# A sweep of matmul operand placements, with scratch operands and scratch PSUM, inserted between the first FFN and the first mixer

A Trainium2 kernel in Tile, reviewed for correctness before it was run.

## The reference

~~~python
import math
import jax, jax.numpy as jnp
from jax import lax
import numpy as np
D_MODEL = 1024
BATCH = 1
SEQ = 256
DEPTH = 2
MEM_LEN = 256
N_MEM_HEADS = 4
MEM_HEAD_DIM = D_MODEL // N_MEM_HEADS
D_FF = 2816
MIX_WIDTH = D_MODEL
GROUP_WIDTH = MIX_WIDTH // 4
MLSTM_HEADS = 4
MLSTM_HEAD_DIM = GROUP_WIDTH // MLSTM_HEADS
MLSTM_CHUNK = 64
CONV_WIDTH = 4
POOL_GROUPS = 4
POOL_WINDOWS = (2, 4, 8, 16)
POOL_GROUP_DIM = GROUP_WIDTH // POOL_GROUPS
DIL_HEADS = 4
DIL_HEAD_DIM = GROUP_WIDTH // DIL_HEADS
DIL_PATTERNS = ((128, 1), (512, 4), (2048, 16))
DIFF_HEADS = 4
DIFF_HEAD_DIM = GROUP_WIDTH // DIFF_HEADS
DIFF_QK_HALF = DIFF_HEAD_DIM // 2
ATTN_BLOCK = 128
T5_BUCKETS = 32
T5_MAX_DIST = 2048
N_BIAS_HEADS = DIL_HEADS + DIFF_HEADS
IN_WIDTHS = (GROUP_WIDTH, GROUP_WIDTH, GROUP_WIDTH, GROUP_WIDTH, MLSTM_HEADS, MLSTM_HEADS,
             GROUP_WIDTH,
             GROUP_WIDTH, GROUP_WIDTH, GROUP_WIDTH,
             GROUP_WIDTH, GROUP_WIDTH, GROUP_WIDTH)
IN_WIDTH = sum(IN_WIDTHS)
RMS_EPS = 1e-6
SUBLN_EPS = 1e-5
kernel_name = "hybrid_parallel_groups_mlstm_pool_dilated_diff"
def _rms_norm(x, g, eps=RMS_EPS):
    xf = x.astype(jnp.float32)
    y = xf * lax.rsqrt(jnp.mean(xf * xf, axis=-1, keepdims=True) + eps)
    return (y * g.astype(jnp.float32)).astype(x.dtype)
def _swiglu(u, w_gate, w_up, w_down):
    return (jax.nn.silu(u @ w_gate) * (u @ w_up)) @ w_down
def _split_cols(z, widths):
    out, off = [], 0
    for w in widths:
        out.append(z[..., off:off + w])
        off += w
    return out
def _t5_bucket(dist):
    max_exact = T5_BUCKETS // 2
    d = jnp.maximum(dist, 1).astype(jnp.float32)
    large = max_exact + (jnp.log(d / max_exact) / math.log(T5_MAX_DIST / max_exact)
                         * (T5_BUCKETS - max_exact)).astype(jnp.int32)
    large = jnp.minimum(large, T5_BUCKETS - 1)
    return jnp.where(dist < max_exact, dist, large)
def _causal_conv(u, w, b):
    K, S = w.shape[0], u.shape[1]
    up = jnp.pad(u, ((0, 0), (K - 1, 0), (0, 0)))
    out = b
    for j in range(K):
        out = out + up[:, j:j + S] * w[j]
    return out
def _mlstm(q, k, v, o, ig, fg, conv_w, conv_b, gate_b, norm_g):
    B, S, _ = q.shape
    H, dh, L = MLSTM_HEADS, MLSTM_HEAD_DIM, MLSTM_CHUNK
    f32 = jnp.float32
    qk = jax.nn.silu(_causal_conv(jnp.concatenate([q, k], axis=-1), conv_w, conv_b))
    q, k = qk[..., :GROUP_WIDTH], qk[..., GROUP_WIDTH:]
    nc = S // L
    def to_chunks(t):
        return t.astype(f32).reshape(B, nc, L, H, dh).transpose(1, 0, 3, 2, 4)
    def gate_chunks(t):
        return t.reshape(B, nc, L, H).transpose(1, 0, 3, 2)
    qc, kc, vc = to_chunks(q), to_chunks(k) * (dh ** -0.5), to_chunks(v)
    gb = gate_b.astype(f32)
    igc = gate_chunks(ig.astype(f32) + gb[:H])
    lfc = gate_chunks(jax.nn.log_sigmoid(fg.astype(f32) + gb[H:]))
    causal = jnp.tril(jnp.ones((L, L), dtype=bool))
    def step(carry, xs):
        C, n, m = carry
        qq, kk, vv, ii, lf = xs
        b = jnp.cumsum(lf, axis=-1)
        dmat = b[..., :, None] - b[..., None, :] + ii[..., None, :]
        dmat = jnp.where(causal, dmat, -jnp.inf)
        inter_log = b + m[..., None]
        m_t = jnp.maximum(inter_log, jnp.max(dmat, axis=-1))
        inter_w = jnp.exp(inter_log - m_t)
        sc = jnp.einsum('bhtd,bhsd->bhts', qq, kk) * jnp.exp(dmat - m_t[..., None])
        num = inter_w[..., None] * jnp.einsum('bhtd,bhde->bhte', qq, C) \
            + jnp.einsum('bhts,bhse->bhte', sc, vv)
        den = inter_w * jnp.einsum('bhtd,bhd->bht', qq, n) + jnp.sum(sc, axis=-1)
        hh = num / jnp.maximum(jnp.abs(den), jnp.exp(-m_t))[..., None]
        b_last = b[..., -1]
        m_new = m_t[..., -1]
        w_s = jnp.exp(b_last[..., None] - b + ii - m_new[..., None])
        carry_w = jnp.exp(b_last + m - m_new)
        C_new = carry_w[..., None, None] * C + jnp.einsum('bhs,bhsd,bhse->bhde', w_s, kk, vv)
        n_new = carry_w[..., None] * n + jnp.einsum('bhs,bhsd->bhd', w_s, kk)
        return (C_new, n_new, m_new), hh
    init = (jnp.zeros((B, H, dh, dh), f32), jnp.zeros((B, H, dh), f32), jnp.zeros((B, H), f32))
    _, hc = lax.scan(step, init, (qc, kc, vc, igc, lfc))
    hs = hc.transpose(1, 0, 3, 2, 4).reshape(B, S, H, dh)
    mu = jnp.mean(hs, axis=-1, keepdims=True)
    var = jnp.mean(jnp.square(hs - mu), axis=-1, keepdims=True)
    hn = (hs - mu) * lax.rsqrt(var + RMS_EPS) * norm_g.astype(f32).reshape(H, dh)
    y = hn.reshape(B, S, H * dh) * jax.nn.sigmoid(o.astype(f32))
    return y.astype(o.dtype)
def _multiscale_pool(u, w_grp, scale):
    B, S, _ = u.shape
    G, c = POOL_GROUPS, POOL_GROUP_DIM
    f32 = jnp.float32
    ug = u.astype(f32).reshape(B, S, G, c)
    cs = jnp.pad(jnp.cumsum(ug, axis=1), ((0, 0), (1, 0), (0, 0), (0, 0)))
    t = jnp.arange(S)[:, None]
    win = jnp.array(POOL_WINDOWS, dtype=jnp.int32)[None, :]
    lo = jnp.maximum(t + 1 - win, 0)
    g = jnp.arange(G)[None, :]
    total = cs[:, 1:] - cs[:, lo, g]
    mean = total / jnp.minimum(t + 1, win).astype(f32)[None, :, :, None]
    y = jnp.einsum('bsgc,gcd->bsgd', mean - ug, w_grp.astype(f32))
    return (y.reshape(B, S, G * c) * scale.astype(f32)).astype(u.dtype)
def _dilated_branch(q, k, v, bias, dil, n_back):
    B, S, H, dh = q.shape
    f32 = jnp.float32
    L = S // dil
    blk = n_back
    nb = -(-L // blk)
    Lp = nb * blk
    def to_blocks(t):
        t = t.reshape(B, L, dil, H, dh).transpose(0, 2, 3, 1, 4)
        t = jnp.pad(t, ((0, 0), (0, 0), (0, 0), (0, Lp - L), (0, 0)))
        return t.reshape(B, dil, H, nb, blk, dh)
    def with_prev(t):
        prev = jnp.pad(t, ((0, 0), (0, 0), (0, 0), (1, 0), (0, 0), (0, 0)))[:, :, :, :nb]
        return jnp.concatenate([prev, t], axis=4)
    qb = to_blocks(q)
    kb = with_prev(to_blocks(k))
    vb = with_prev(to_blocks(v)).astype(f32)
    s = jnp.einsum('brhnqc,brhnkc->brhnqk', qb, kb).astype(f32) * (dh ** -0.5)
    qi = jnp.arange(blk)[:, None]
    kj = jnp.arange(2 * blk)[None, :]
    delta = qi + blk - kj
    key_idx = jnp.arange(nb)[:, None, None] * blk - blk + kj[None]
    valid = ((delta >= 0) & (delta <= n_back))[None] & (key_idx >= 0)
    s = s + bias[:, jnp.clip(delta, 0, n_back)][None, None, :, None]
    s = jnp.where(valid[None, None, None], s, -jnp.inf)
    m = jnp.max(s, axis=-1, keepdims=True)
    p = jnp.exp(s - m)
    l = jnp.sum(p, axis=-1)
    o = jnp.einsum('brhnqk,brhnkc->brhnqc', p, vb) / l[..., None]
    lse = m[..., 0] + jnp.log(l)
    o = o.reshape(B, dil, H, Lp, dh)[:, :, :, :L].transpose(0, 3, 1, 2, 4).reshape(B, S, H, dh)
    lse = lse.reshape(B, dil, H, Lp)[:, :, :, :L].transpose(0, 3, 1, 2).reshape(B, S, H)
    return o, lse
def _dilated_attention(q, k, v, dil_biases):
    B, S, H, dh = q.shape
    outs, lses = [], []
    for (w, d), b in zip(DIL_PATTERNS, dil_biases):
        o, lse = _dilated_branch(q, k, v, b, d, w // d)
        outs.append(o)
        lses.append(lse)
    wts = jax.nn.softmax(jnp.stack(lses), axis=0)
    o = jnp.sum(wts[..., None] * jnp.stack(outs), axis=0)
    return o.reshape(B, S, H * dh).astype(q.dtype)
def _diff_attention(q, k, v, lam_vecs, subln_g, bias_by_dist, lam_init):
    B, S, H, dv = q.shape
    dk = DIFF_QK_HALF
    f32 = jnp.float32
    scale = dk ** -0.5
    lv = lam_vecs.astype(f32)
    lam = jnp.exp(jnp.sum(lv[0] * lv[1])) - jnp.exp(jnp.sum(lv[2] * lv[3])) + lam_init
    kh = k.transpose(0, 2, 1, 3)
    k1, k2 = kh[..., :dk], kh[..., dk:]
    vh = v.transpose(0, 2, 1, 3).astype(f32)
    nq = S // ATTN_BLOCK
    qb = q.transpose(0, 2, 1, 3).reshape(B, H, nq, ATTN_BLOCK, 2 * dk).transpose(2, 0, 1, 3, 4)
    key_pos = jnp.arange(S)
    def block(args):
        qblk, start = args
        dist = start + jnp.arange(ATTN_BLOCK)[:, None] - key_pos[None, :]
        causal = dist >= 0
        bias = bias_by_dist[:, jnp.clip(dist, 0, S - 1)]
        def attn_map(qq, kk):
            s = jnp.einsum('bhqd,bhkd->bhqk', qq, kk).astype(f32) * scale + bias
            return jax.nn.softmax(jnp.where(causal, s, -jnp.inf), axis=-1)
        a = attn_map(qblk[..., :dk], k1) - lam * attn_map(qblk[..., dk:], k2)
        return jnp.einsum('bhqk,bhkd->bhqd', a, vh)
    o = lax.map(block, (qb, jnp.arange(nq) * ATTN_BLOCK))
    o = o.transpose(1, 0, 3, 2, 4).reshape(B, S, H, dv)
    o = o * lax.rsqrt(jnp.mean(o * o, axis=-1, keepdims=True) + SUBLN_EPS) * subln_g.astype(f32)
    o = o * (1.0 - lam_init)
    return o.reshape(B, S, H * dv).astype(q.dtype)
def _hybrid_mixer(u, w_in, w_out, conv_w, conv_b, gate_b, mlstm_g, pool_w, pool_scale,
                  dil_biases, lam_vecs, subln_g, diff_bias, lam_init):
    B, S, _ = u.shape
    z = u @ w_in
    qa, ka, va, oa, ia, fa, pb, qc, kc, vc, qd, kd, vd = _split_cols(z, IN_WIDTHS)
    ya = _mlstm(qa, ka, va, oa, ia, fa, conv_w, conv_b, gate_b, mlstm_g)
    yb = _multiscale_pool(pb, pool_w, pool_scale)
    yc = _dilated_attention(qc.reshape(B, S, DIL_HEADS, DIL_HEAD_DIM),
                            kc.reshape(B, S, DIL_HEADS, DIL_HEAD_DIM),
                            vc.reshape(B, S, DIL_HEADS, DIL_HEAD_DIM), dil_biases)
    yd = _diff_attention(qd.reshape(B, S, DIFF_HEADS, DIFF_HEAD_DIM),
                         kd.reshape(B, S, DIFF_HEADS, DIFF_HEAD_DIM),
                         vd.reshape(B, S, DIFF_HEADS, DIFF_HEAD_DIM),
                         lam_vecs, subln_g, diff_bias, lam_init)
    y = jnp.concatenate([ya, yb, yc, yd], axis=-1)
    return y @ w_out
def _cross_attention(u, mem_n, wq, wkv, wo):
    B, S, D = u.shape
    M = mem_n.shape[1]
    q = (u @ wq).reshape(B, S, N_MEM_HEADS, MEM_HEAD_DIM)
    kv = mem_n @ wkv
    k = kv[..., :D].reshape(B, M, N_MEM_HEADS, MEM_HEAD_DIM)
    v = kv[..., D:].reshape(B, M, N_MEM_HEADS, MEM_HEAD_DIM)
    s = jnp.einsum('bshd,bmhd->bhsm', q, k).astype(jnp.float32) * (MEM_HEAD_DIM ** -0.5)
    p = jax.nn.softmax(s, axis=-1)
    o = jnp.einsum('bhsm,bmhd->bshd', p, v.astype(jnp.float32)).astype(u.dtype)
    return o.reshape(B, S, D) @ wo
def setup_inputs(seed: int = 0) -> dict:
    key = jax.random.key(seed)
    keys = jax.random.split(key, 40)
    counter = [0]
    f32 = jnp.float32
    Lr, D, F = DEPTH, D_MODEL, D_FF
    def next_key():
        kk = keys[counter[0]]
        counter[0] += 1
        return kk
    def nrm(shape, scale):
        return jax.random.normal(next_key(), shape, f32) * scale
    def gain(shape):
        return 1.0 + 0.05 * jax.random.normal(next_key(), shape, f32)
    fgate_init = jnp.broadcast_to(jnp.linspace(3.0, 6.0, MLSTM_HEADS, dtype=f32), (Lr, MLSTM_HEADS))
    return {
        "x": nrm((BATCH, SEQ, D), 1.0),
        "mem": nrm((BATCH, MEM_LEN, D), 1.0),
        "t5_bias": nrm((T5_BUCKETS, N_BIAS_HEADS), 0.5),
        "ffn1_norm": gain((Lr, D)),
        "ffn1_w_gate": nrm((Lr, D, F), D ** -0.5),
        "ffn1_w_up": nrm((Lr, D, F), D ** -0.5),
        "ffn1_w_down": nrm((Lr, F, D), F ** -0.5),
        "mix_norm": gain((Lr, D)),
        "w_in": nrm((Lr, D, IN_WIDTH), D ** -0.5),
        "mlstm_conv_w": nrm((Lr, CONV_WIDTH, 2 * GROUP_WIDTH), CONV_WIDTH ** -0.5),
        "mlstm_conv_b": nrm((Lr, 2 * GROUP_WIDTH), 0.02),
        "mlstm_gate_b": jnp.concatenate([nrm((Lr, MLSTM_HEADS), 0.1),
                                         fgate_init + nrm((Lr, MLSTM_HEADS), 0.1)], axis=-1),
        "mlstm_norm": gain((Lr, GROUP_WIDTH)),
        "pool_w": nrm((Lr, POOL_GROUPS, POOL_GROUP_DIM, POOL_GROUP_DIM), POOL_GROUP_DIM ** -0.5),
        "pool_scale": gain((Lr, GROUP_WIDTH)),
        "diff_lambda": nrm((Lr, 4, DIFF_QK_HALF), 0.1),
        "diff_subln": gain((Lr, DIFF_HEAD_DIM)),
        "w_out": nrm((Lr, MIX_WIDTH, D), MIX_WIDTH ** -0.5),
        "xattn_norm": gain((Lr, D)),
        "mem_norm": gain((Lr, D)),
        "xattn_wq": nrm((Lr, D, D), D ** -0.5),
        "xattn_wkv": nrm((Lr, D, 2 * D), D ** -0.5),
        "xattn_wo": nrm((Lr, D, D), D ** -0.5),
        "ffn2_norm": gain((Lr, D)),
        "ffn2_w_gate": nrm((Lr, D, F), D ** -0.5),
        "ffn2_w_up": nrm((Lr, D, F), D ** -0.5),
        "ffn2_w_down": nrm((Lr, F, D), F ** -0.5),
        "final_norm": gain((D,)),
    }
def reference(x, mem, t5_bias, ffn1_norm, ffn1_w_gate, ffn1_w_up, ffn1_w_down, mix_norm, w_in,
              mlstm_conv_w, mlstm_conv_b, mlstm_gate_b, mlstm_norm, pool_w, pool_scale,
              diff_lambda, diff_subln, w_out, xattn_norm, mem_norm, xattn_wq, xattn_wkv, xattn_wo,
              ffn2_norm, ffn2_w_gate, ffn2_w_up, ffn2_w_down, final_norm):
    S = x.shape[1]
    dil_biases = [t5_bias[_t5_bucket(jnp.arange(w // d + 1) * d), :DIL_HEADS].T
                  for (w, d) in DIL_PATTERNS]
    diff_bias = t5_bias[_t5_bucket(jnp.arange(S)), DIL_HEADS:].T
    h = x
    for l in range(DEPTH):
        lam_init = 0.8 - 0.6 * math.exp(-0.3 * l)
        h = h + 0.5 * _swiglu(_rms_norm(h, ffn1_norm[l]), ffn1_w_gate[l], ffn1_w_up[l], ffn1_w_down[l])
        h = h + _hybrid_mixer(_rms_norm(h, mix_norm[l]), w_in[l], w_out[l],
                              mlstm_conv_w[l], mlstm_conv_b[l], mlstm_gate_b[l], mlstm_norm[l],
                              pool_w[l], pool_scale[l], dil_biases,
                              diff_lambda[l], diff_subln[l], diff_bias, lam_init)
        h = h + _cross_attention(_rms_norm(h, xattn_norm[l]), _rms_norm(mem, mem_norm[l]),
                                 xattn_wq[l], xattn_wkv[l], xattn_wo[l])
        h = h + 0.5 * _swiglu(_rms_norm(h, ffn2_norm[l]), ffn2_w_gate[l], ffn2_w_up[l], ffn2_w_down[l])
    return _rms_norm(h, final_norm)
_drawn_inputs = setup_inputs
def setup_inputs(seed=0):
    import zlib
    import numpy as np
    out = dict(_drawn_inputs(seed))
    spreads = {}
    factors = {'mlstm_conv_b': 7.697,
     'mlstm_norm': 3.524,
     'xattn_norm': 8.0,
     'mem_norm': 6.288,
     'ffn2_norm': 3.642}
    for name, (base, spread) in spreads.items():
        noise = np.random.default_rng([zlib.crc32(name.encode()), seed]).standard_normal(out[name].shape)
        drawn = base * np.exp(spread * noise) if base else spread * noise
        out[name] = __import__('jax').numpy.asarray(drawn.astype(out[name].dtype))
    for name, factor in factors.items():
        out[name] = (out[name] * factor).astype(out[name].dtype)
    return out
~~~

## The kernel before

This version passed the check below.

Parts that the change does not touch are left out, as marked.

~~~python
import math
from contextlib import ExitStack
import numpy as np
import concourse.bass as bass
import concourse.tile as tile
from concourse import mybir
from concourse._compat import with_exitstack
F32 = mybir.dt.float32
F32R = mybir.dt.float32r
BF16 = mybir.dt.bfloat16
AF = mybir.ActivationFunctionType
ALU = mybir.AluOpType
AX = mybir.AxisListType
L = 2
T = 256
D = 1024
KD = D // 128
FF = 2816
NG = FF // 256
KF = FF // 128
GW = 256
PAD_X, PAD_W = 48, 32
EPS = 1e-6
SUB_EPS = 1e-5
NEG = -1e30
SLAB = 1040
SPLIT = 2176
PLACES = {"pair": (1048, 8), "triple": (1080, 24), "moving": (1080, 56), "wide": (1096, 56)}
Z_OFF = {"qa": 0, "ka": 256, "va": 512, "oa": 768, "ia": 1024, "fa": 1028, "pb": 1032,
         "qc": 1288, "kc": 1544, "vc": 1800, "qd": 2056, "kd": 2312, "vd": 2568}
Z_ORDER = ["qa", "ka", "va+ia", "oa+fa", "qd", "kd", "vd", "qc", "kc", "vc", "pb"]
KV_EARLY = ["K0", "K1", "K2", "K3", "V0", "V1", "V2"]
KV_LATE = ["V3"]
OUT_ORDER = [0, 1, 2, 3, 6, 7, 4, 5]
MIX_ORDER = """qa  ka  va+ia cq  oa+fa ck gates  qd  kd rows  vd cols  qc ms0 mem  kc ds0  vc mp0 mp1 ds1  pb ms2 df0
    K0 mp2 mp3 dp0 df1 mout  K1 ds2 dp1  K2 mgain df2  K3 pool ds3 mback  V0 df3 dp2 cs0  V1 dp3 dout cf0 cf1 pout
    V2 dgain cs2""".split()
OUT_HOOKS = {0: ("cp0", "dback"), 1: ("cf2", "cf3"), 2: ("cp2",), 3: ("cout",)}
C_PER_LAYER = 66
C_FFN1, C_MIX, C_XATT, C_MEM, C_FFN2, C_CONVW, C_CONVB, C_MLN, C_POOL, C_SUB = \
    0, 8, 16, 24, 32, 40, 56, 60, 62, 64
C_FINAL = L * C_PER_LAYER
N_CHAN = C_FINAL + 8
def slab_plan():
    plan = []
    for l in range(L):
        for f in ("ffn1", "ffn2"):
            if f == "ffn2":
                plan += [("z:" + u, l, i, 1024) for i in range(2) for u in Z_ORDER[:2]]
                plan += [("z:" + u, l, i, 1040 if "+" in u else 1024) for u in Z_ORDER[2:] for i in range(2)]
                plan += [("kv:" + u, l, i, 1024) for u in KV_EARLY for i in range(2)]
                plan += [("w_out", l, k, 1024) for k in range(KD)]
                plan += [("kv:" + u, l, i, 1024) for u in KV_LATE for i in range(2)]
                plan += [("wq:%d" % hd, l, i, 1024) for i in range(2) for hd in range(2)]
                plan += [("wq:%d" % hd, l, i, 1024) for hd in range(2, 4) for i in range(2)]
                plan += [("wo", l, k, 1024) for k in range(KD)]
            plan += [(f + ":%s:0" % a, l, i, 1024) for i in range(2) for a in "gu"]
            plan += [(f + ":%s:%d" % (a, g), l, i, 1024) for g in range(1, NG) for a in "gu" for i in range(2)]
            plan += [(f + ":dn", l, i, 1024) for i in range(NG * 2)]
    return plan
def kind(u, l, i):
    if "+" in u:
        return "wide"
    if u in ("z:vd", "z:vc") or u.startswith("kv:V"):
        return "moving"
    if u[:2] in ("z:", "kv") or u in ("w_out", "wo") or (u == "ffn2:dn" and l == L - 1 and i >= NG * 3 // 2):
        return "triple"
    return "pair"
def fold(w):
    k, n = w.shape
    return w.reshape(k // 128, 128, n).transpose(1, 0, 2)
def lay_out(inp):
    a = {n: np.asarray(v) for n, v in inp.items()}
    f = np.float32
    parts = []
    cache = {}
    def once(key, fn):
        if key not in cache:
            cache[key] = fn()
        return cache[key]
    def part(u, l, i):
        if u.startswith("ffn"):
            name, kind = u.split(":")[:2]
            if kind in "gu":
                g = int(u.split(":")[2])
                w = once((name, kind, l), lambda: fold(a[name + ("_w_gate" if kind == "g" else "_w_up")][l]))
                return w[:, 4 * i:4 * i + 4, g * 256:g * 256 + 256]
            wd = once((name, "d", l), lambda: np.ascontiguousarray(
                fold(a[name + "_w_down"][l]).reshape(128, KF, 4, 256).transpose(0, 2, 1, 3)).reshape(128, KF * 4, 256))
            return wd[:, 4 * i:4 * i + 4]
        if u.startswith("z:"):
            w = once(("z", l), lambda: fold(a["w_in"][l]))
            cols = [w[:, 4 * i:4 * i + 4, Z_OFF[n]:Z_OFF[n] + (4 if n in ("ia", "fa") else 256)]
                    for n in u[2:].split("+")]
            return np.concatenate(cols, axis=2)
        if u.startswith("kv:"):
            w = once(("kv", l), lambda: fold(a["xattn_wkv"][l]))
            c = int(u[4]) * 256 + (D if u[3] == "V" else 0)
            return w[:, 4 * i:4 * i + 4, c:c + 256]
        if u.startswith("wq:"):
            w = once(("wq", l), lambda: fold(a["xattn_wq"][l]))
            c = int(u[3:]) * 256
            return w[:, 4 * i:4 * i + 4, c:c + 256]
        w = once((u, l), lambda: fold(a[{"w_out": "w_out", "wo": "xattn_wo"}[u]][l]))
        i = OUT_ORDER[i] if u == "w_out" else i
        return w[:, i:i + 1]
    plan = slab_plan()
    wall = np.empty(128 * sum(p[3] for p in plan), f)
    o = 0
    for u, l, i, n in plan:
        wall[o:o + 128 * n] = part(u, l, i).reshape(-1)
        o += 128 * n
    chan = np.zeros((128, N_CHAN), f)
    def col(c, v):
        v = v.reshape(-1, 128).T
        chan[:, c:c + v.shape[1]] = v
    for l in range(L):
        b = l * C_PER_LAYER
        col(b + C_FFN1, a["ffn1_norm"][l])
        col(b + C_MIX, a["mix_norm"][l])
        col(b + C_XATT, a["xattn_norm"][l])
        col(b + C_MEM, a["mem_norm"][l])
        col(b + C_FFN2, a["ffn2_norm"][l])
        for j in range(4):
            col(b + C_CONVW + 4 * j, a["mlstm_conv_w"][l][j])
        col(b + C_CONVB, a["mlstm_conv_b"][l])
        col(b + C_MLN, a["mlstm_norm"][l])
        col(b + C_POOL, a["pool_scale"][l])
        col(b + C_SUB, np.concatenate([a["diff_subln"][l]] * 2))
    col(C_FINAL, a["final_norm"])
    poolw = np.zeros((128, L, 2, 128), f)
    for l in range(L):
        for g in range(4):
            r = slice((g % 2) * 64, (g % 2) * 64 + 64)
            poolw[r, l, g // 2, r] = a["pool_w"][l, g]
    def tok(v):
        return np.ascontiguousarray(fold(np.ascontiguousarray(v[0].T))).reshape(128, KD * T)
    t = np.arange(T)
# ... lines 139 to 165 left out
class Weights:
    def __init__(self, tc, ctx, wall, nraw, nhl, ahead):
# ... lines 168 to 174 left out
        self.raw_p = ctx.enter_context(tc.tile_pool(name="wraw", bufs=nraw))
        self.hl_p = ctx.enter_context(tc.tile_pool(name="whl", bufs=nhl))
# ... lines 177 to 180 left out
    def load(self, mid=None):
# ... lines 182 to 184 left out
        r = self.raw_p.tile([128, SLAB], F32, name="raw", tag="raw")
# ... lines 186 to 193 left out
    def split(self, mid=None):
# ... lines 195 to 200 left out
        t = self.hl_p.tile([128, SPLIT], F32R, name="whl", tag="whl")
# ... lines 202 to 224 left out
def trunk(ctx: ExitStack, tc: tile.TileContext, xT, memT, wall, chan, gateb, dlam, t5, poolw, c128, small, out):
    nc = tc.nc
    V, S, G, PE = nc.vector, nc.scalar, nc.gpsimd, nc.tensor
    const = ctx.enter_context(tc.tile_pool(name="const", bufs=1))
    res = ctx.enter_context(tc.tile_pool(name="res", bufs=1))
    big = ctx.enter_context(tc.tile_pool(name="big", bufs=8))
    zp = ctx.enter_context(tc.tile_pool(name="zp", bufs=13))
    at = ctx.enter_context(tc.tile_pool(name="at", bufs=2))
    sm = ctx.enter_context(tc.tile_pool(name="sm", bufs=2))
    pp = ctx.enter_context(tc.tile_pool(name="pp", bufs=2, space=bass.MemoryType.PSUM))
    ps = ctx.enter_context(tc.tile_pool(name="ps", bufs=4, space=bass.MemoryType.PSUM))
    dr = ctx.enter_context(tc.tile_pool(name="dr", bufs=1, space=bass.MemoryType.DRAM))
    W = Weights(tc, ctx, wall, 4, 5, 4)
    def pproj():
        return pp.tile([128, 1024], F32, name="pj", tag="pj")
    def psmall():
        return ps.tile([128, 512], F32, name="pq", tag="pq")
    def ztile(name, dt=F32):
        return zp.tile([128, 542], dt, name=name, tag="z")
    def pair(ap):
        return ap.rearrange("p (a b) -> p a b", a=2)
    warm = zp.tile([128, 1084], BF16, name="warm", tag="z")
    G.memset(warm[:, 0:512], 0.0)
    hall = res.tile([128, KD + KD * T], F32, name="h")
    h = hall[:, KD:].rearrange("p (k t) -> p k t", k=KD)
    ch = const.tile([128, N_CHAN], F32, name="ch")
# ... lines 251 to 262 left out
    cc = const.tile([128, 896], F32, name="cc")
    ident = cc[:, 0:128]
    nu0 = cc[:, 128:384]
    invc = cc[:, 384:896].rearrange("p (a b) -> p a b", a=2)
    ones = const.tile([128, 1], F32, name="ones")
    G.memset(ones[:], 1.0)
    onesr = const.tile([128, 1], F32R, name="onesr")
    V.tensor_copy(out=onesr[:], in_=ones[:])
    epsc = const.tile([128, 1], F32, name="epsc")
    G.memset(epsc[:], EPS)
    nhalf = const.tile([128, 8], F32, name="nhalf")
    G.memset(nhalf[:], -0.5)
    va = const.tile([128, 2, 4, 65], F32, name="va")
    G.memset(va[:, :, :, 64:65], 1.0)
    prod4 = const.tile([128, 64 + PAD_X], F32, name="prod4")
    xs = res.tile([128, KD, 2, T], F32R, name="xs")
# ... lines 279 to 283 left out
    def after(b, a):
        tc.add_manual_dep(b.ins, a.ins.name,
# ... lines 286 to 288 left out
    class Norm:
# ... lines 290 to 306 left out
        def row(self):
            v = psmall()
            w = ones
            if not self.quick:
                a, b = self.rows
                two = ztile("sr", F32R)
                V.tensor_tensor(out=a, in0=a, in1=b, op=ALU.add)
                S.copy(out=two[:, 0:256], in_=a)
                V.tensor_tensor(out=two[:, 256:512], in0=a, in1=two[:, 0:256].bitcast(F32), op=ALU.subtract)
                self.rows, w = [two[:, 0:256], two[:, 256:512]], onesr
            n = len(self.rows)
            for i, row in enumerate(self.rows):
                PE.matmul(v[:, 0:256], w[:, 0:1].to_broadcast([128, 128]), row, start=(i == 0), stop=(i == n - 1))
            r = sm.tile([128, T], F32, name="rb", tag="rb")
# ... lines 321 to 327 left out
        def rstd(self):
            rows = self.rows
            if not self.quick:
                V.tensor_tensor(out=rows[0], in0=rows[0], in1=rows[1], op=ALU.add)
                rows = rows[:1]
            v = psmall()
            n = len(rows)
            for i, row in enumerate(rows):
                for b in range(2):
                    PE.matmul(v[:, b:b + 1], row[:, b * 128:b * 128 + 128], ones[:, 0:1],
                              start=(b == 0 and i == 0), stop=(b == 1 and i == n - 1), skip_group_check=True)
            r = sm.tile([128, 2], F32, name="r_tok", tag="r_tok")
            m = sm.tile([128, 2], F32, name="ms", tag="ms")
# ... lines 341 to 343 left out
    def row_bcast(r, copy=True):
        b = psmall()
        for i in range(2):
            PE.matmul(b[:, i * 128:i * 128 + 128], r[:, i:i + 1].to_broadcast([128, 128]), ident,
                      start=(i == 0), stop=(i == 1), skip_group_check=True)
        if not copy:
            return b
        rb = sm.tile([128, T], F32, name="rb", tag="rb")
# ... lines 352 to 355 left out
    def mm3(o, w, x, first, last):
        PE.matmul(o, w(0), x[:, 0, :], start=first, stop=False, skip_group_check=True)
        PE.matmul(o, w(0), x[:, 1, :], start=False, stop=False, skip_group_check=True)
        PE.matmul(o, w(1), x[:, 0, :], start=False, stop=last, skip_group_check=True)
    def mm2(o, w, x, first, last):
        PE.matmul(o.rearrange("p (s t) -> p s t", s=2), w(0), x, start=first, stop=False, skip_group_check=True)
        PE.matmul(o[:, 0:256], w(1), x[:, 0, :], start=False, stop=last, skip_group_check=True)
    def join(p, n0=0, n=2):
        v = p[:, n0 * 512:(n0 + n) * 512].rearrange("p (a s t) -> p a s t", a=n, s=2)
# ... lines 365 to 398 left out
    def proj_M(u, l, x, width):
# ... lines 400 to 402 left out
        for i in range(2):
            w = W.get(u, l, i, width)
            for kk in range(4):
                k = 4 * i + kk
                for b in range(2):
                    c = slice(b * 128, b * 128 + 128)
                    for n, (i_, j_) in enumerate(((0, 0), (0, 1), (1, 0))):
                        PE.matmul(o[b], x(k)[:, i_, c], w[j_][:, kk, :], start=(k == 0 and n == 0 and (b == 0 or step == 512)),
                                  stop=(k == KD - 1 and n == 2 and (b == 1 or step == 512)), skip_group_check=True)
            flush()
        return p if width == 256 else o
    xk = lambda k: xs[:, k, :, :]
    def split_pair(j, c):
        for k in (2 * j, 2 * j + 1):
            split_rows(h[:, k, :], c, k, xs[:, k, 0, :], xs[:, k, 1, :])
    def new_rows(j, c, norm):
        if c is not None:
# ... lines 420 to 425 left out
    for j in range(4):
        row = lambda k: split_rows(h[:, k, :], None, k, xs[:, k, 0, :], xs[:, k, 1, :])
        row(2 * j)
        W.split(lambda: row(2 * j + 1))
    for j in range(4):
        norm.add(h[:, 2 * j:2 * j + 2, :])
    for _ in range(3):
        W.load()
    nc.sync.dma_start(out=cc[:], in_=c128[:, 0:896])
    gained = {}
    def final_gain(k):
# ... lines 437 to 440 left out
    def ffn(l, name, norm, c_next, extra=()):
        fs, rbs = [], []
        first = l == 0 and name == "ffn1"
        def finish(g, gate, up):
# ... lines 445 to 448 left out
            if g == 0:
                rb05 = sm.tile([128, T + PAD_W], F32, name="rb05", tag="rb05", bufs=1)
                S.activation(out=rb05[:, 0:T], in_=rbs[0][:], func=AF.Copy, scale=0.5)
                rbs.append(rb05[:, 0:T])
            V.tensor_tensor(out=up[:, 0:512], in0=gate[:, 0:512], in1=up[:, 0:512], op=ALU.mult)
            tag = ("y", "m", "kv")[min(g // 4, 2)]
            f = big.tile([128, 1024], F32R, name="fs", tag=tag, bufs=7 if tag == "kv" else 4)
            S.copy(out=part(f, 0), in_=pair(up[:, 0:512]))
# ... lines 457 to 518 left out
    def out_proj(u, l, y, order, c_next, hooks=()):
        two = [pproj() for _ in range(2)]
        banks = [two[j % 2][:, (j // 2) * 512:(j // 2) * 512 + 512] for j in range(4)]
        slabs = []
        nxt = Norm()
# ... lines 524 to 543 left out
    memd = dr.tile([128, KD * T], F32, name="memd")
    def mem_tile(j, src):
        m = big.tile([128, 512], F32, name="mem", tag="kv", bufs=7)
# ... lines 547 to 561 left out
    sel = const.tile([64, 4], F32R, name="sel")
    mhl = const.tile([64, 384], F32R, name="mhl")
    G.memset(mhl.bitcast(F32)[:], 0.0)
    pw = const.tile([128, L, 2, 128], F32, name="pw")
    gb = const.tile([128, L, 8], F32, name="gb")
    t5s = const.tile([32, 8], F32, name="t5s")
    bt = const.tile([128, 8, 256], F32, name="bt")
    maskb = const.tile([128, 128], BF16, name="maskb")
    identb = const.tile([128, 128], BF16, name="identb")
    nlam = const.tile([128, L], F32, name="nlam")
    subg = const.tile([128, L], F32, name="subg")
    def tables():
# ... lines 574 to 583 left out
        selt = sm.tile([64, 4], F32, name="selt", tag="selt", bufs=1)
# ... lines 585 to 589 left out
        with tc.issue_after(keep["start"].ins):
            V.tensor_copy(out=sel[:], in_=selt[:])
        pb = psmall()
        PE.matmul(pb[0:8, :], t5s[:], hot[0:32, 0:512], start=True, stop=True)
        rows = ztile("rows")
        V.tensor_tensor(out=rows[0:8, 0:512], in0=pb[0:8, :], in1=crt[0:8, 0:512], op=ALU.add)
        drow = dr.tile([8, 512], F32, name="drow")
        ld(out=drow[:], in_=rows[0:8, 0:512])
        keep["drow"] = drow
        V.tensor_copy(out=maskb[:], in_=maskf[:, 0:128])
        V.tensor_copy(out=identb[:], in_=ident)
        with tc.issue_after(keep["start"].ins):
            lambdas(dl)
# ... lines 603 to 618 left out
    def flip_rows():
        anti = ztile("anti", F32R)[:, 0:128]
        V.tensor_copy(out=anti, in_=antif)
        for i in range(4):
            bh, bl = keep["bhl%d" % i]
            pf = psmall()
            PE.matmul(pf[:], anti, bh[:, 0:512], start=True, stop=False)
            PE.matmul(pf[:], anti, bl[:, 0:512], start=False, stop=True)
            S.copy(out=bt[:, 2 * i:2 * i + 2, :], in_=pair(pf[:]))
    def lambdas(dl):
        for l in range(L):
# ... lines 630 to 633 left out
            e = sm.tile([128, 2], F32, name="le", tag="le")
            V.tensor_reduce(out=e[:], in_=pr, axis=AX.X, op=ALU.add)
            ee = sm.tile([128, 2], F32, name="lee", tag="lee")
# ... lines 637 to 641 left out
    def mixer(l, norm, c_next):
        cb = l * C_PER_LAYER
        R = []
# ... lines 645 to 649 left out
        def yk(k):
            if k // 2 not in ys:
                ys[k // 2] = big.tile([128, 1024], F32R, name="ys", tag="y", bufs=4)
# ... lines 653 to 657 left out
        def back(t, k0, gains):
            p = psmall()
            for c in range(2):
                for b in range(2):
                    PE.transpose(p[:, c * 256 + b * 128:c * 256 + b * 128 + 128],
                                 t[:, b * 256 + c * 128:b * 256 + c * 128 + 128], ident)
            for c in range(2):
                y_out(p[:, c * 256:c * 256 + 256], k0 + c, gains(c))
        z = {}
        def stack(u, t):
# ... lines 668 to 670 left out
            two = [big.tile([128, 1024], F32R, name=u + "s", tag="y", bufs=4) for _ in range(2)]
            z[u] = [two[g // 2][:, (g % 2) * 512:(g % 2) * 512 + 512] for g in range(4)]
            for g in range(4):
                for i, src in enumerate((hi, lo, hi) if u == "qd" else (hi, hi, lo)):
                    nc.sync.dma_start(out=z[u][g][32 * i:32 * i + 32, :].bitcast(F32), in_=src.bitcast(F32)[32 * g:32 * g + 32, 0:512])
        def emit(u):
# ... lines 677 to 724 left out
            elif u == "va+ia":
                o = proj_M("z:" + u, l, xk, 260)
                r = rstd()[0]
                ig = sm.tile([128, 2, 4], F32, name="ig", tag="ig")
# ... lines 729 to 734 left out
            else:
# ... lines 736 to 738 left out
                fg = sm.tile([128, 2, 4], F32, name="fg", tag="fg")
                rh = sm.tile([128, 2], F32, name="rh", tag="rh")
# ... lines 741 to 749 left out
        def group_rms(src, eps, f=1.0):
            sq = ztile("gsq")
            S.activation(out=sq[:, 0:512], in_=src, func=AF.Square)
            va_ = sm.tile([128, 8], F32, name="gv", tag="gv")
            V.tensor_reduce(out=va_[:], in_=sq[:, 0:512].rearrange("p (a b) -> p a b", a=8), axis=AX.X, op=ALU.add)
            V.tensor_scalar(out=va_[:], in0=va_[:], scalar1=f / 64, scalar2=f * eps, op0=ALU.mult, op1=ALU.add)
            rs = sm.tile([128, 8], F32, name="gr", tag="gr")
# ... lines 757 to 771 left out
        def mlstm_gates():
            fg, ig = z["fg"], z["ig"]
            na = sm.tile([128, 8], F32, name="na", tag="na")
# ... lines 775 to 778 left out
            tc.add_manual_dep(e.ins, pre.ins.name, mybir.DependencyInfo(mybir.DependencyClass.NoSync, mybir.DependencyReason.DATA),
                              reason="table set")
            S.activation(out=na[:], in_=na[:], func=AF.Ln, bias=ones[:, 0:1])
            lf = sm.tile([128, 2, 4], F32, name="lf", tag="lf")
            V.scalar_tensor_tensor(out=lf[:].rearrange("p a b -> p (a b)"), in0=fgf, scalar=0.0, in1=na[:], op0=ALU.min,
                                   op1=ALU.subtract)
            z["lf"] = lf
        def mlstm_rows():
            lf, ig = z["lf"], z["ig"]
            pa = psmall()
            PE.matmul(pa[0:4, 0:256], lf[:, 0, :], nu0, start=True, stop=False, skip_group_check=True)
            PE.matmul(pa[0:4, 0:128], ig[:, 0, :], ident, start=False, stop=False, skip_group_check=True)
            PE.matmul(pa[0:4, 128:256], ig[:, 1, :], ident, start=False, stop=False, skip_group_check=True)
            PE.matmul(pa[0:4, 128:256], lf[:, 1, :], nu0[:, 0:128], start=False, stop=True, skip_group_check=True)
            ar = sm.tile([4, 256], F32, name="ar", tag="ar", bufs=1)
            V.tensor_copy(out=ar[:], in_=pa[0:4, 0:256])
            mr = sm.tile([4, 256], F32, name="mrow", tag="mrow", bufs=1)
# ... lines 796 to 800 left out
        def mlstm_cols():
            ar, mr, ig = z["ar"], z["mr"], z["ig"]
            pt = psmall()
            for i, src in enumerate((ar[:, 0:128], ar[:, 128:256], mr[:, 0:128], mr[:, 128:256])):
                PE.matmul(pt[:, 4 * i:4 * i + 4], src, ident[0:4, 0:4], start=(i == 0), stop=(i == 3), skip_group_check=True)
            am = sm.tile([128, 16], F32, name="am", tag="am")
            V.tensor_copy(out=am[:], in_=pt[:, 0:16])
            et = sm.tile([128, 8], F32, name="et", tag="et")
# ... lines 809 to 812 left out
        def mlstm_scores(hd):
            qs, ks, am = z["qs"], z["ks"], z["am"]
            c0 = (hd // 2) * 256
            two = (hd, hd + 1)
            wts = []
            for i in two:
                pw_ = psmall()
                PE.matmul(pw_[:, 0:384], sel[:, i:i + 1].to_broadcast([64, 128]), mhl[:], start=True, stop=False,
                          skip_group_check=True)
                PE.matmul(pw_[:].rearrange("p (a b) -> p a b", a=2)[:, :, 0:128], identb[:],
                          maskb[:].unsqueeze(1).to_broadcast([128, 2, 128]), start=False, stop=True, skip_group_check=True)
                wt = at.tile([128, 384], F32, name="wt", tag="att")
                S.activation(out=wt[:, 0:256], in_=pw_[:, 0:256], func=AF.Exp, bias=am[:, i:i + 1])
                S.activation(out=wt[:, 256:384], in_=pw_[:, 256:384], func=AF.Exp, bias=am[:, 4 + i:5 + i])
                wts.append(wt)
            ps2 = [psmall() for _ in two]
            half = [slice(0, 64), slice(64, 128)]
            for p, r in zip(ps2, half):
                PE.matmul(p[:, 0:256], ks[r, c0:c0 + 128], qs[r, c0:c0 + 256], start=True, stop=False, skip_group_check=True)
            for p, r in zip(ps2, half):
                PE.matmul(p[:, 256:384], ks[r, c0 + 128:c0 + 256], qs[r, c0 + 128:c0 + 256], start=False, stop=True,
                          skip_group_check=True)
            for i, p, wt in zip(two, ps2, wts):
                sc = at.tile([128, 384], F32, name="sc", tag="sc", bufs=3)
                V.scalar_tensor_tensor(out=sc[:], in0=p[:, 0:384], scalar=0.125, in1=wt[:], op0=ALU.mult, op1=ALU.mult)
                z["sc%d" % i] = sc
        def mlstm_pv(hd):
            va, sc = z["va"], z["sc%d" % hd]
            if hd == 0:
                z["pn"] = [psmall(), pproj()[:, 0:512]]
            pn = z["pn"]
            o = slice(hd * 65, hd * 65 + 65)
            PE.matmul(pn[0][:, o], sc[:, 0:128], va[:, 0, hd, :], start=(hd == 0), stop=(hd == 3), skip_group_check=True)
            PE.matmul(pn[1][:, o], sc[:, 128:256], va[:, 0, hd, :], start=(hd == 0), stop=False, skip_group_check=True)
            PE.matmul(pn[1][:, o], sc[:, 256:384], va[:, 1, hd, :], start=False, stop=(hd == 3), skip_group_check=True)
        def mlstm_out():
            pn, et = z["pn"], z["et"]
            hh = ztile("hh")
            den = sm.tile([128, 2, 4], F32, name="den", tag="den")
# ... lines 852 to 861 left out
            mu = sm.tile([128, 8], F32, name="mu", tag="mu")
# ... lines 863 to 873 left out
        def scores(maps):
            ps_ = [psmall() for _ in maps]
            for (qt, kt, rows, c0, head, name), p in zip(maps, ps_):
                PE.matmul(p[:, 0:128], qt[rows, c0:c0 + 128], kt[rows, c0:c0 + 128], start=True, stop=False, skip_group_check=True)
            for (qt, kt, rows, c0, head, name), p in zip(maps, ps_):
                PE.matmul(p[:, 128:384], qt[rows, c0 + 128:c0 + 256], kt[rows, c0:c0 + 256], start=False, stop=True,
                          skip_group_check=True)
            ret = []
            for (qt, kt, rows, c0, head, name), p in zip(maps, ps_):
                s = at.tile([128, 384], F32, name="att", tag="att")
                nm = sm.tile([128, 2], F32, name="nm", tag="nm", bufs=4)
                e = at.tile([128, 384], F32, name=name, tag=name, bufs=2 if name == "e1" else 1)
                ll = sm.tile([128, 2], F32, name="ll", tag="ll", bufs=4)
# ... lines 887 to 893 left out
        def flip(e):
            p = psmall()
            for i in range(3):
                PE.transpose(p[:, i * 128:i * 128 + 128], e[:, i * 128:i * 128 + 128], ident)
            t = at.tile([128, 384], F32, name="sc", tag="sc", bufs=3)
            S.copy(out=t[:], in_=p[:, 0:384])
            return t
        def diff_scores(hd):
            qd, kd = z["qd"], z["kd"]
            if hd == 0:
                z["rl"] = sm.tile([128, 4, 2], F32, name="rl", tag="rl")
# ... lines 905 to 908 left out
            cf = sm.tile([128, 2], F32, name="cf", tag="cf")
# ... lines 910 to 919 left out
        def diff_pv(hd):
            vd, t = z["vd"], z["t%d" % hd]
            if hd == 0:
                z["po"] = psmall()
            po = z["po"]
            vs = lambda b: vd[:, b * 256 + hd * 64:b * 256 + hd * 64 + 64]
            o = hd * 64
            PE.matmul(po[:, o:o + 64], t[:, 0:128], vs(0), start=(hd == 0), stop=False, skip_group_check=True)
            PE.matmul(po[:, 256 + o:320 + o], t[:, 128:256], vs(0), start=False, stop=False, skip_group_check=True)
            PE.matmul(po[:, 256 + o:320 + o], t[:, 256:384], vs(1), start=False, stop=(hd == 3), skip_group_check=True)
        def diff_out():
            po, rl = z["po"], z["rl"]
# ... lines 932 to 944 left out
        def dil_scores(hd):
            qc, kc = z["qc"], z["kc"]
            c0 = (hd // 2) * 256
            two = scores([(qc, kc, slice(64 * i, 64 * i + 64), c0, hd + i, "e1") for i in range(2)])
            for i, (e, ll) in enumerate(two):
                V.reciprocal(out=ll[:], in_=ll[:])
                V.tensor_scalar(out=e[:, 0:128], in0=e[:, 0:128], scalar1=ll[:, 0:1], scalar2=None, op0=ALU.mult)
# ... lines 952 to 955 left out
        def dil_pv(hd):
            vc = z["vc"]
            if hd == 0:
                z["po2"] = psmall()
            po2 = z["po2"]
            c0 = (hd // 2) * 256
            vs = lambda b, i: vc[:, b * 256 + (hd + i) * 64:b * 256 + (hd + i) * 64 + 64]
            for i in range(2):
                PE.matmul(po2[64 * i:64 * i + 64, c0:c0 + 256], vs(0, i), z["t%d" % (hd + i)][:, 0:256], start=(hd == 0), stop=False,
                          skip_group_check=True)
            for i in range(2):
                PE.matmul(po2[64 * i:64 * i + 64, c0 + 128:c0 + 256], vs(1, i), z["t%d" % (hd + i)][:, 256:384], start=False,
                          stop=(hd == 2), skip_group_check=True)
        def dil_out():
            for c in range(2):
# ... lines 971 to 990 left out
        def pool_out():
            dd = z["dd"]
            pq = psmall()
            for c in range(2):
                PE.matmul(pq[:, c * 256:c * 256 + 256], pw[:, l, c, :], dd[:, c * 256:c * 256 + 256], start=(c == 0),
                          stop=(c == 1), skip_group_check=True)
            for c in range(2):
                y_out(pq[:, c * 256:c * 256 + 256], 2 + c, gcol(cb + C_POOL, c))
        ms = []
        mk = lambda k: hl(ms[k // 2], k % 2)
        def mem_rows():
            for j in range(4):
                m = mem_tile(j, memd)
                ms.append(big.tile([128, 1024], F32R, name="ms", tag="m", bufs=4))
                for a in range(2):
                    x = mk(2 * j + a)
                    split_rows(m[:, a * 256:a * 256 + 256], cb + C_MEM, 2 * j + a, x[:, 0, :], x[:, 1, :])
        kv = {}
        def kv_unit(u):
            def ev(_, p):
                last = u == KV_LATE[-1]
                t = big.tile([128, 1024], F32R, name=u, tag="m" if last else "kv", bufs=4 if last else 7)
                kv[u] = t
                halves(p, t)
            if u[0] == "K":
                proj_T(["kv:" + u], l, mk, ev, whole=True)
            else:
                ev(u, proj_M("kv:" + u, l, mk, 256))
        steps = {"cq": lambda: mlstm_conv("qa", 0, "qs"), "ck": lambda: mlstm_conv("ka", 1, "ks"), "gates": mlstm_gates, "rows": mlstm_rows, "cols": mlstm_cols, "mout": mlstm_out, "mgain": mlstm_gain, "dgain": diff_gain,
                 "mback": mlstm_back, "dout": diff_out, "dback": diff_back, "cout": dil_out, "pool": pool, "pout": pool_out,
                 "mem": mem_rows}
        for i in range(4):
            for n, f in (("ms", mlstm_scores), ("mp", mlstm_pv), ("ds", diff_scores), ("df", diff_flip), ("dp", diff_pv),
                         ("cs", dil_scores), ("cf", dil_flip), ("cp", dil_pv)):
                steps[n + str(i)] = lambda i=i, f=f: f(i)
        for st in MIX_ORDER:
            if st in steps:
                steps[st]()
            elif st[0] in "KV":
                kv_unit(st)
            else:
                emit(st)
        nxt = out_proj("w_out", l, yk, OUT_ORDER, c_next, {i: [steps[n] for n in v] for i, v in OUT_HOOKS.items()})
        for u_ in KV_LATE:
            kv_unit(u_)
        return nxt, kv
    def cross(l, norm, kv, c_next):
        R = []
        os_ = [big.tile([128, 1024], F32R, name="os", tag="y", bufs=4) for _ in range(4)]
        ok = lambda k: hl(os_[k // 2], k % 2)
        st = {}
        def wq(hd):
            hds = (0, 1) if hd == 0 else (hd,)
            for i in hds:
                st["q", i] = big.tile([128, 1024], F32R, name="xq", tag="m", bufs=4)
            if hd == 0:
                def scale():
                    r = norm.rstd()
                    r16 = sm.tile([128, 2], F32, name="r16", tag="r16")
                    V.tensor_scalar(out=r16[:], in0=r[:], scalar1=1.0 / 16, scalar2=None, op0=ALU.mult)
                    R.append(r16)
                later.extend([lambda: None] * 2)
                later.append(scale)
            proj_T(["wq:%d" % i for i in hds], l, xk, lambda u, p: halves(p, st["q", int(u[3:])]))
        def scores(hd):
            qt, kt = st["q", hd], kv["K%d" % hd]
            p = psmall()
            for b in range(2):
                for d in range(2):
                    mm3(p[:, b * 256:b * 256 + 256], lambda i: hl(qt, d)[:, i, b * 128:b * 128 + 128], hl(kt, d),
                          b == 0 and d == 0, b == 1 and d == 1)
            nm = sm.tile([128, 2], F32, name="nm", tag="nm", bufs=4)
            V.tensor_reduce(out=nm[:], in_=pair(p[:]), axis=AX.X, op=ALU.max, negate=True)
            V.tensor_tensor(out=nm[:], in0=nm[:], in1=R[0][:], op=ALU.mult)
            e = ztile("xe")
            ll = sm.tile([128, 2], F32, name="ll", tag="ll", bufs=4)
            for b in range(2):
                S.activation(out=e[:, b * 256:b * 256 + 256], in_=p[:, b * 256:b * 256 + 256], func=AF.Exp, bias=nm[:, b:b + 1],
                             scale=R[0][:, b:b + 1], accum_out=ll[:, b:b + 1])
            V.reciprocal(out=ll[:], in_=ll[:])
            for b in range(2):
                V.tensor_scalar(out=e[:, b * 256:b * 256 + 256], in0=e[:, b * 256:b * 256 + 256], scalar1=ll[:, b:b + 1],
                                scalar2=None, op0=ALU.mult)
            st["e", hd] = e
        def flip(hd):
            e = st["e", hd]
            p = psmall()
            for b in range(2):
                for m in range(2):
                    PE.transpose(p[:, m * 256 + b * 128:m * 256 + b * 128 + 128],
                                 e[:, b * 256 + m * 128:b * 256 + m * 128 + 128], ident)
            t = big.tile([128, 1024], F32R, name="xt", tag="m", bufs=4)
            halves(p, t)
            st["t", hd] = t
        def pv(hd):
            t, vt = st["t", hd], kv["V%d" % hd]
            p = psmall()
            for d in range(2):
                for m in range(2):
                    mm3(p[:, d * 256:d * 256 + 256], lambda i: hl(vt, m)[:, i, d * 128:d * 128 + 128], hl(t, m),
                          d == 0 and m == 0, d == 1 and m == 1)
            halves(p, os_[hd])
        wq(0)
        scores(0)
        wq(2)
        scores(1)
        flip(0)
        wq(3)
        scores(2)
        flip(1)
        pv(0)
        hooks = {0: (lambda: scores(3), lambda: flip(2), lambda: pv(1)), 2: (lambda: flip(3), lambda: pv(2)), 4: (lambda: pv(3),)}
        return out_proj("wo", l, ok, list(range(KD)), c_next, hooks)
    for l in range(L):
        cb = l * C_PER_LAYER
        norm = ffn(l, "ffn1", norm, cb + C_MIX, {1: (tables,), 3: (toeplitz,), 4: (mem_norm,), 6: (split_bias,), 7: (flip_rows,)} if l == 0 else ())
        norm, kv = mixer(l, norm, cb + C_XATT)
        norm = cross(l, norm, kv, cb + C_FFN2)
        norm = ffn(l, "ffn2", norm, None if l == L - 1 else cb + C_PER_LAYER + C_FFN1)
    pr = norm.row()
    for i, (k, n) in enumerate(((0, 1), (1, 1), (2, 2), (4, 2), (6, 2))):
        o = gained[k // 2][:, (k % 2) * 256:(k % 2 + n) * 256].rearrange("p (a b) -> p a b", a=n)
        V.tensor_tensor(out=o, in0=o, in1=pr[:, 0:256].unsqueeze(1).to_broadcast([128, n, T]), op=ALU.mult)
        (nc.sync, nc.scalar)[i % 2].dma_start(out=out[:, 256 * k:256 * (k + n)].rearrange("p (a b) -> p a b", a=n), in_=o)
_INS = ["xT", "memT", "wall", "chan", "gateb", "dlam", "t5", "poolw", "c128", "small"]
def kernel(**inputs):
    import concourse.bacc as _bacc
    import concourse.tile as _tile
    from concourse.bass_utils import run_bass_kernel_spmd as _run
    nc = _bacc.Bacc("TRN2", target_bir_lowering=False, num_devices=1)
    laid = lay_out(inputs)
    arrays, args = {}, []
    for name in _INS:
        a = np.ascontiguousarray(laid[name])
        arrays[f"in_{name}_dram"] = a
        args.append(nc.dram_tensor(f"in_{name}_dram", a.shape, mybir.dt.from_np(a.dtype), kind="ExternalInput").ap())
    args.append(nc.dram_tensor("out_0_dram", (128, KD * T), F32, kind="ExternalOutput").ap())
    with _tile.TileContext(nc) as tc:
        trunk(tc, *args)
    r = _run(nc, [arrays], core_ids=[0])
    got = np.asarray(r.results[0]["out_0_dram"]).reshape(128, KD, T)
    return np.ascontiguousarray(got.transpose(2, 1, 0)).reshape(1, T, D)
~~~

## The change

The new `grid_of_places` issues the kernel's three matmul shapes (`two`, `three`, `move`) over a grid of operand offsets modulo 512 bytes, so that the cost of each placement can be read from a trace. Different kinds of PE work from `interrupt` come before each run, and the `KICKS` list adds alternating placements. Operands are copies of `xs`, and results go to two private PSUM banks that are copied to a scratch tile at the end. The sweep runs once, in layer 0 after `ffn1`, and the model's own computation is left as it was.

~~~diff
--- before.py
+++ after.py
@@ -24,8 +24,9 @@
 SUB_EPS = 1e-5
 NEG = -1e30
 SLAB = 1040
 SPLIT = 2176
+KICKS = [(64, r) for r in range(64, 512, 64)] + [(0, 0), (32, 0), (96, 0), (128, 0), (64, 32), (64, 480), (128, 192), (0, 64), (128, 448)]
 PLACES = {"pair": (1048, 8), "triple": (1080, 24), "moving": (1080, 56), "wide": (1096, 56)}
 Z_OFF = {"qa": 0, "ka": 256, "va": 512, "oa": 768, "ia": 1024, "fa": 1028, "pb": 1032,
          "qc": 1288, "kc": 1544, "vc": 1800, "qd": 2056, "kd": 2312, "vd": 2568}
 Z_ORDER = ["qa", "ka", "va+ia", "oa+fa", "qd", "kd", "vd", "qc", "kc", "vc", "pb"]
@@ -1100,11 +1101,66 @@
         flip(1)
         pv(0)
         hooks = {0: (lambda: scores(3), lambda: flip(2), lambda: pv(1)), 2: (lambda: flip(3), lambda: pv(2)), 4: (lambda: pv(3),)}
         return out_proj("wo", l, ok, list(range(KD)), c_next, hooks)
+    def grid_of_places():
+        f4 = ztile("f4")
+        V.tensor_copy(out=f4[:, 0:512], in_=xs[:, 0, :, :].bitcast(F32).rearrange("p s t -> p (s t)"))
+        r4 = big.tile([128, 1024], F32R, name="r4", tag="kv", bufs=7)
+        w4 = big.tile([128, 1024], F32R, name="w4", tag="kv", bufs=7)
+        for t in (r4, w4):
+            for c in range(2):
+                V.tensor_copy(out=t[:, c * 512:c * 512 + 512], in_=f4[:, 0:512])
+        a, q = psmall(), psmall()
+        def wp(i, place, n):
+            o = 512 * i + place // 4
+            return w4[:, o:o + n]
+        xa, x0, x1 = r4[:, 0:512], r4[:, 0:256], r4[:, 256:512]
+        mm = lambda n, w, x: PE.matmul(a[:, 0:n], w, x, start=True, stop=True, skip_group_check=True)
+        def interrupt(n):
+            if n in (0, 4):
+                for b in range(2):
+                    PE.matmul(q[:, b:b + 1], cc[:, b * 128:b * 128 + 128], ones[:, 0:1], start=True, stop=True, skip_group_check=True)
+            if n in (1, 4):
+                for b in range(3):
+                    PE.transpose(q[:, 0:128], cc[:, 128 * b:128 * b + 128], ident)
+            if n == 2:
+                for b in range(3):
+                    PE.matmul(q[:, 0:64], w4[:, 128 * b:128 * b + 128], r4[:, 0:64], start=True, stop=True, skip_group_check=True)
+            if n == 3:
+                PE.matmul(q[:, 0:128], identb[:], maskb[:], start=True, stop=True, skip_group_check=True)
+        def two(p, r):
+            mm(512, wp(0, p, 128), xa)
+            mm(256, wp(1, r, 128), x0)
+        def three(p, r):
+            mm(256, wp(0, p, 128), x0)
+            mm(256, wp(0, p, 128), x1)
+            mm(256, wp(1, r, 128), x0)
+        def move(p, r):
+            mm(256, x0[:, 0:128], wp(0, p, 256))
+            mm(256, x0[:, 0:128], wp(1, r, 256))
+            mm(256, x1[:, 0:128], wp(0, p, 256))
+        places = range(0, 512, 64)
+        for f, reps in ((two, 4), (three, 3), (move, 3)):
+            for p in places:
+                for r in places:
+                    for n in range(5):
+                        interrupt(n)
+                        for i in range(reps):
+                            f(p, r)
+        for k in KICKS:
+            for n in range(5):
+                interrupt(n)
+                for g in range(5):
+                    for i in range((4, 2)[g % 2]):
+                        two(*((64, 0), k)[g % 2])
+        V.tensor_copy(out=f4[:, 0:512], in_=a[:])
+        V.tensor_copy(out=f4[:, 0:128], in_=q[:, 0:128])
     for l in range(L):
         cb = l * C_PER_LAYER
         norm = ffn(l, "ffn1", norm, cb + C_MIX, {1: (tables,), 3: (toeplitz,), 4: (mem_norm,), 6: (split_bias,), 7: (flip_rows,)} if l == 0 else ())
+        if l == 0:
+            grid_of_places()
         norm, kv = mixer(l, norm, cb + C_XATT)
         norm = cross(l, norm, kv, cb + C_FFN2)
         norm = ffn(l, "ffn2", norm, None if l == L - 1 else cb + C_PER_LAYER + C_FFN1)
     pr = norm.row()
~~~

## The check

The check is the build for the chip, then a run in the instruction-level simulator with its race detector on. The run must end, and the outputs must be finite and agree with the reference within bounds. The ways it can end:

A. it passes
B. a data race: two accesses to the same memory (SBUF, PSUM or DRAM) that nothing orders, a PSUM bank conflict among them
C. a semaphore race: a wait that different increments can meet, or an increment or clear that is not ordered with a wait and can change what the wait sees
D. deadlock or hang: instructions wait on each other for ever, whether the build finds the cycle, the simulator stops, or the run times out
E. NaN or inf turns up in an output or on the way
F. wrong values: finite, but they differ from the reference by more than the check allows
G. a read of memory that was never written or still holds another tile's data, or an access out of bounds
H. the build refuses the kernel: no space, an operand or instruction that the hardware rules do not allow, or a check of the builder such as low-precision accumulation
I. the chip stops the program with an error

## The review, before the run

**Effect on the model's data.** The sweep writes only `f4`, `r4`, `w4`, `a` and `q`, all fresh tiles. It reads `xs`, `cc`, `ident`, `ones`, `identb` and `maskb`. No later code reads its tiles, so wrong output values could only come from a reused slot, and Tile orders slot reuse.

**Initialised reads.**
- `xs[:, 0, :, :]` is first written by the opening `split_rows` loop. If some rows for the mixer are still deferred, the copy takes older finite values and the later write waits for it.
- `f4` is 542 wide, but only columns 0:512 are written and read.
- `r4` and `w4` are filled over all 1024 columns by the two-trip `c` loop.
- `identb` and `maskb` are written in `tables()`, a hook of this same `ffn` call, so they are traced earlier.
- `cc[:, 0:384]` lies inside the 896 loaded columns.

**Bounds.** `wp` gives `o = 512 * i + place // 4`. The grid reaches at most 512 + 112 + 256 = 880 columns, in `move`. `KICKS` reaches 512 + 120 + 128 = 760 for place 480. Both are below 1024, and every offset is a whole number of elements.

**PSUM `a`.** This tile fills one bank, and the largest output is 512 fp32, exactly that bank. The first call is `two`, whose `mm(512, ...)` writes every column. The last matmul is `mm(256, ...)` with `start=True`, which clears the written-bits of columns 256:512 before `in_=a[:]` reads them.

This is the doubtful place. The Trainium skill's PSUM page says that a first-matmul flag clears only bits, and that the untouched data stays readable. The passing version already relies on this in `flip`: several `PE.transpose` calls write separate columns of one bank, then `S.copy` reads all 384. The read is therefore finite.

**PSUM `q`.** The last interrupt is `n == 4`, whose transposes write columns 0:128, exactly what the final copy reads. Every `q` matmul has `start=True, stop=True`, so no group is open when a transpose comes. The mask product can be about -1e30, which is finite in fp32, and it is overwritten.

**Ordering.** All writers of `a` and `q` are on PE. The only reader is VectorE, at the end, through tracked tiles. `a` and `q` are separate banks, and the two final writes to `f4` are both on VectorE. The chain from `f4` to `r4`/`w4` to PE is ordinary tracked read-after-write.

**Slots.**
- `ps` has four slots. The sweep needs two, and the `ffn` results it follows are in SBUF.
- Tag `kv` has seven. The three FFN tiles (g = 8, 9, 10) and the earlier memory tiles have their consumers ahead of the sweep. `r4` and `w4` match the tag's shape and `bufs=7`, and free before K0..V2 need all seven.
- Tag `z` has thirteen and the sweep holds one. By then `flip_rows` has consumed the bias pieces.
- Nothing in the sweep waits on the mixer, so no cycle over slots can close.

**Operand rules.** `r4` and `w4` are written with F32R output by `tensor_copy`, as `onesr` is, so the rounded-producer condition holds. Both operands of each matmul share a dtype: F32R, F32 or BF16. F32 transposes write F32. One new shape is an F32R matmul with 64 moving columns; no shown rule forbids it.

**Size.** The grid issues 64 × 5 × (8 + 9 + 9) = 8320 matmuls plus 64 × 3 × 14 = 2688 interrupts. The kicks add 16 × 5 × 32 = 2560 plus 224. That is about 13,800 extra PE instructions, all straight-line, with no slab consumed from `W`, so the weight plan stays in step. Build and simulation get much longer; a time limit is the main external risk.

**Python details.** `two(*((64, 0), k)[g % 2])` indexes the pair first and then unpacks it. `KICKS` has 7 + 9 = 16 two-element entries. All names are in `trunk`'s scope.

Least trust: the full-bank read of `a` after a half-bank `start=True`, followed by the instruction count.

Chances: A 90%, B 1%, C 1%, D 3%, E 1%, F 1%, G 1%, H 2%, I 0%.

Forecast: A.

## The result

The version passed the check. It also gave the right result on a Trainium2 chip.

## An earlier try

An earlier version of this change read memory that it had not written, or went out of bounds:

~~~text
RuntimeError: Attempt to read data for psum tensor pq_1929 (id: 38) accessed memory that's potentially conflicting with
  - pq_1097 (line 242, id: 23)
~~~

From that version to this one:

~~~diff
--- before.py
+++ after.py
@@ -1148,19 +1148,19 @@
                         for i in range(reps):
                             f(p, r)
         for k in KICKS:
             for n in range(5):
                 interrupt(n)
                 for g in range(5):
                     for i in range((4, 2)[g % 2]):
                         two(*((64, 0), k)[g % 2])
         V.tensor_copy(out=f4[:, 0:512], in_=a[:])
-        V.tensor_copy(out=f4[:, 0:512], in_=q[:])
+        V.tensor_copy(out=f4[:, 0:128], in_=q[:, 0:128])
     for l in range(L):
         cb = l * C_PER_LAYER
         norm = ffn(l, "ffn1", norm, cb + C_MIX, {1: (tables,), 3: (toeplitz,), 4: (mem_norm,), 6: (split_bias,), 7: (flip_rows,)} if l == 0 else ())
         if l == 0:
             grid_of_places()
         norm, kv = mixer(l, norm, cb + C_XATT)
         norm = cross(l, norm, kv, cb + C_FFN2)
         norm = ffn(l, "ffn2", norm, None if l == L - 1 else cb + C_PER_LAYER + C_FFN1)
     pr = norm.row()
~~~

## Which parts matter

Each of these was run through the same check:

- the change without its part at lines 1107 to 1107 (from `norm, kv = mixer(l, norm, cb + C_XATT)`) of the kernel before: passed the check

## Why

The sweep writes only tiles it allocates itself (`f4`, `r4`, `w4`, `a`, `q`), so the faults to look for first are an illegal read of its own, or a clash over slots and order. No model output depends on what it computes.

**The read of `q`.** An earlier try decides this place. No write to `q` goes past column 127:
- `interrupt(0)` writes columns 0 and 1.
- `interrupt(1)` and `interrupt(4)` write `q[:, 0:128]`; `interrupt(4)` also writes columns 0 and 1.
- `interrupt(2)` writes `q[:, 0:64]`.
- `interrupt(3)` writes `q[:, 0:128]`.

The tile is 512 columns wide, because `psmall` returns `[128, 512]`. The `pq` tag has only four slots, so the bank had earlier owners. The earlier try ended with `V.tensor_copy(out=f4[:, 0:512], in_=q[:])`, which reads columns 128 to 511 that `q` never wrote. The simulator refused a read of `pq_1929` as "potentially conflicting with" `pq_1097`, another tile of the same tag.

The only difference to the version that passes is `V.tensor_copy(out=f4[:, 0:128], in_=q[:, 0:128])`. The read now equals the widest write.

**The read of `a`.** `V.tensor_copy(out=f4[:, 0:512], in_=a[:])` takes the whole bank, and it stood in both tries. It is legal because `two` issues `mm(512, wp(0, p, 128), xa)`, which covers all 512 columns.

The `mm(256, ...)` that follows has `start=True`. According to the Trainium skill's PSUM page, such a matmul clears status bits over the bank but leaves the data it does not write. The pass shows that the simulator lets the upper half be read after it. If all three shapes had been 256 wide, columns 256:512 of `a` would have been in the position of `q`'s upper columns; that variant was not run.

**Operand bounds.** With `o = 512 * i + place // 4`, the slice end `o + n` peaks at 512 + 112 + 256 = 880 in `move` and at 512 + 120 + 128 = 760 for place 480. Both lie inside the 1024 columns that the `for c in range(2)` copies fill.

**Order.** PE alone writes `a` and `q`, and VectorE alone reads them, once, at the end. `r4` and `w4` are written on VectorE before PE reads them. `identb` and `maskb` come from `tables`, a hook of the `ffn` call just above. Tile turns these tracked accesses into waits, and the race detector found nothing.

**Slots.** Two of four `pq`, two of seven `kv` and one of thirteen `z` are held. `r4` and `w4` are free after their last reads on PE, the others after the final copies. Nothing in the sweep depends on the mixer code that follows. The build found no deadlock.

**Length.** The grid and the kicks come to 8320 + 2688 + 2560 + 224 = 13,792 `PE.matmul` and `PE.transpose` calls. The run still ended.

The run with the call left out also passed. It shows only that `KICKS` and the uncalled function are harmless. The evidence does not settle whether `pq_1929` is the name given to `q`, though the one-line repair makes that all but certain. It also does not check the values that the sweep computes, since nothing reads the last contents of `f4`.

## On a chip

This version also gave the right result on a Trainium2 chip, so for the model's output the pass does not rest on the simulator alone. The values in `a` and `q` and the cost of each placement reach no output, as the code shows, so neither run checks them against anything.

## The review in hindsight

The forecast was right. The deciding step was the comparison of written and read columns for `q`: "whose transposes write columns 0:128, exactly what the final copy reads". The earlier try failed when exactly that equality was missing.

For the read that passes, the last interrupt is enough, because its transposes write every column that is read. That no write to `q` anywhere goes past column 127 is what explains the failure of the wider read.

One support was weaker than it was made to look. For `a[:]` the review cited `flip`, whose transposes write separate columns of one bank. Whether `PE.transpose` sets the flag that clears the bank's status bits is not shown, so that is no firm precedent for a half-bank `start=True` followed by a full read. The stronger argument was already there: `mm(512, ...)` writes every column, and clearing bits leaves data. "Least trust" went to that read, while the earlier try had failed at the read of `q`.

## What to carry to other kernels

When scratch PSUM is added to a kernel with a small rotating pool, list the columns of every write to each tile that comes before the read, and compare their union with the columns read. In a PSUM slot that had an earlier owner, a full-tile `tensor_copy` of a partly written tile touches that owner's bytes, and the simulator refuses it, even if the result is thrown away. Here a `start=True` matmul narrower than the bank did not make the rest unreadable, since the same tile had written it before. It does clear the status bits of the bank in the quadrants it writes, so check that no accumulation group is still open there: by the same PSUM page, that group's next matmul without the flag would overwrite its partial sum.
